# A change to a kernel

A Trainium2 kernel in raw Bass. Each change is traced through the code before it is run; then its result is given, and at the end why.

## The inputs

From the reference program:

~~~python
D_MODEL = 1024
BATCH = 1
SEQ = 512
DEPTH = 2
PLE_DIM = 256
A_HEADS = 8
A_HEAD_DIM = 64
IDX_HEADS = 4
IDX_DIM = 64
TOPK_MAX = 256
B_HEADS = 8
B_NOPE = 64
B_ROPE = 32
B_V = 64
Q_LORA = 384
KV_LORA = 256
C_CH = 512
CONV_W = 31
N_BRANCH = 3
BRANCH_W = 512
FF = (8 * D_MODEL + 3 * 256 - 1) // (3 * 256) * 256
ROPE_THETA = 10000.0
Q_BLOCK = 128
LN_EPS = 1e-5
RMS_EPS = 1e-6
ALPHA = (2 * DEPTH) ** 0.25
OUT_SCALE = (8 * DEPTH) ** -0.25
IN_SIZES = (A_HEADS * A_HEAD_DIM, A_HEAD_DIM, A_HEAD_DIM,
            IDX_HEADS * IDX_DIM, IDX_DIM, IDX_HEADS,
            Q_LORA, KV_LORA, B_ROPE,
            2 * C_CH,
            N_BRANCH * D_MODEL)
IN_SPLITS = tuple(int(v) for v in np.cumsum(IN_SIZES)[:-1])
N_IN = int(sum(IN_SIZES))
kernel_name = "hybrid_dsa_mla_conformer_deepnorm"
_drawn_inputs = setup_inputs
def setup_inputs(seed: int = 0) -> dict:
    key = jax.random.key(seed)
    ks = jax.random.split(key, 24)
    f32 = jnp.float32
    nrm = lambda k, shp, sc: jax.random.normal(k, shp, f32) * sc
    L, D = DEPTH, D_MODEL
    offset = jax.random.randint(ks[2], (BATCH, 1), 0, SEQ, dtype=jnp.int32)
    return {
        "x": nrm(ks[0], (BATCH, SEQ, D), 1.0),
        "p": nrm(ks[1], (DEPTH, BATCH, SEQ, PLE_DIM), 1.0),
        "positions": offset + jnp.arange(SEQ, dtype=jnp.int32)[None, :],
        "w_in": nrm(ks[3], (L, D, N_IN), D ** -0.5),
        "b_gate": nrm(ks[4], (L, N_BRANCH, D), 0.02),
        "q_norm_g": 1.0 + nrm(ks[5], (L, Q_LORA), 0.02),
        "w_uq": nrm(ks[6], (L, Q_LORA, B_HEADS * (B_NOPE + B_ROPE)), Q_LORA ** -0.5),
        "kv_norm_g": 1.0 + nrm(ks[7], (L, KV_LORA), 0.02),
        "w_ukv": nrm(ks[8], (L, KV_LORA, B_HEADS * (B_NOPE + B_V)), KV_LORA ** -0.5),
        "conv_w": nrm(ks[9], (L, CONV_W, C_CH), CONV_W ** -0.5),
        "conv_b": nrm(ks[10], (L, C_CH), 0.02),
        "conv_ln_g": 1.0 + nrm(ks[11], (L, C_CH), 0.02),
        "conv_ln_b": nrm(ks[12], (L, C_CH), 0.02),
        "w_branch": nrm(ks[13], (L, N_BRANCH, BRANCH_W, D), BRANCH_W ** -0.5 * OUT_SCALE),
        "w_out": nrm(ks[14], (L, D, D), D ** -0.5 * OUT_SCALE),
        "ln1_g": 1.0 + nrm(ks[15], (L, D), 0.02),
        "ln1_b": nrm(ks[16], (L, D), 0.02),
        "w_ffn_in": nrm(ks[17], (L, D, 2 * FF), D ** -0.5),
        "w_ffn_out": nrm(ks[18], (L, FF, D), FF ** -0.5 * OUT_SCALE),
        "w_ple_gate": nrm(ks[19], (L, D, D), D ** -0.5),
        "w_ple_proj": nrm(ks[20], (L, PLE_DIM, D), PLE_DIM ** -0.5 * OUT_SCALE),
        "ln2_g": 1.0 + nrm(ks[21], (L, D), 0.02),
        "ln2_b": nrm(ks[22], (L, D), 0.02),
    }
def setup_inputs(seed=0):
    import zlib
    import numpy as np
    out = dict(_drawn_inputs(seed))
    spreads = {}
    factors = {'b_gate': 8.0,
     'q_norm_g': 8.0,
     'w_uq': 3.286,
     'kv_norm_g': 8.0,
     'conv_b': 8.0,
     'conv_ln_g': 8.0,
     'conv_ln_b': 8.0}
    for name, (base, spread) in spreads.items():
        noise = np.random.default_rng([zlib.crc32(name.encode()), seed]).standard_normal(out[name].shape)
        drawn = base * np.exp(spread * noise) if base else spread * noise
        out[name] = __import__('jax').numpy.asarray(drawn.astype(out[name].dtype))
    for name, factor in factors.items():
        out[name] = (out[name] * factor).astype(out[name].dtype)
    return out
~~~

## The kernel

This version passes the check below. Parts that the changes do not touch are left out, as marked.

~~~python
from contextlib import ExitStack
import numpy as np
import concourse.bass as bass
from concourse import mybir
ALU = mybir.AluOpType
ACT = mybir.ActivationFunctionType
F32 = mybir.dt.float32
F32R = mybir.dt.float32r
I32 = mybir.dt.int32
P = 128
D = 1024
S = 512
L = 2
NT = S // P
DK = D // P
PLE = 256
AH, AD = 8, 64
IH, ID = 4, 64
TOPK = min(256, S // 4)
BH, BN, BR, BV = 8, 64, 32, 64
BQ = BN + BR
# ... lines 22 to 24 left out
FF = (8 * D + 3 * 256 - 1) // (3 * 256) * 256
# ... lines 26 to 28 left out
ALPHA = float((2 * L) ** 0.25)
# ... lines 30 to 42 left out
N_IN = C_GATE + 3 * D
# ... lines 44 to 47 left out
GROUP_K = {"idx": DK, "cq": DK, "ckv": DK, "qa": DK, "uq": QL // P, "ukv": KVL // P}
# ... lines 49 to 52 left out
T_GATE = T_U + 6 + 4
# ... lines 54 to 64 left out
assert TILES % 4 == 0
TILE = 1024
LEAD = 3
WS = 4
STAT = (0, 6)
FILL, FILL_BANK = ((3, 0, 0), (6, 3, 9)), (7, 4)
# ... lines 71 to 77 stand in the diff
START = 1
PAR, _at = {}, 0
for _n, _c in (("bg", 3 * DK), ("cw", CK * CW), ("gq", 3), ("gkv", 2), ("cb", CK), ("clg", CK), ("clb", CK),
               ("l1g", DK), ("l1b", DK), ("l2g", DK), ("l2b", DK)):
    PAR[_n] = _at
    _at += _c
NPAR = _at
HALVED = PAR["gq"]
UNITS = 2 * AH * NT
# ... lines 87 to 93 left out
PT = 3 * P
Y_SPLIT = {57 + c: c for c in range(4)}
KA_SLOT = 8
SELECT_ROUNDS, SELECT_FRONT = TOPK // 8, 12
SELECT = [(k, part, qt) for k in range(SELECT_ROUNDS) for part in range(2) for qt in range(NT - 1, 0, -1)]
SELECT_LATE = SELECT[6 * SELECT_FRONT:]
LATE_SLOT = 2
KEEP_SLOT = LATE_SLOT + len(SELECT_LATE) // 2
# ... lines 102 to 118 left out
    steps = [("rope", 0), ("prep", ("B", 0)), ("prep keys", ("B", 0))]
# ... lines 120 to 167 left out
HALF = S // 2
# ... lines 169 to 235 left out
FRONT = [("tile", t) for t in range(T_CONV)] + [("scratch", n) for n in range(4)] + [("tile", T_CONV)]
FRONT += [("scratch", n) for n in range(4, SCRATCH_T)] + [("tile", T_CONV + 1)]
for _q, _after in enumerate(([("tile", T_CONV + 2)], [("first half", T_CONV + 3)], [("tile", T_CONV + 3)])):
    FRONT += [("scratch", SCRATCH_T + IH * _q + _h) for _h in range(IH)] + _after
FRONT += [("tile", t) for t in range(T_U, T_GATE)]
CONV_PLACE = {}
# ... lines 242 to 248 stand in the diff
VS_FI = VS_LN1 + V_LN1
V_FI = NR + NG + 3 * (NS - NG)
VS_LN2 = VS_FI + V_FI
V_LAYER = VS_LN2 + V_LN2
class Steps:
    def __init__(self, engine, semaphore):
        self.engine, self.semaphore, self.base, self.n = engine, semaphore, 0, 0
    def stage(self, base):
        self.base, self.n = base, 0
    def done(self, instruction):
        instruction.then_inc(self.semaphore, 1)
        self.n += 1
    def wait(self, back=0):
        self.engine.wait_ge(self.semaphore, self.base + (self.n - back))
    def end(self, name, n):
        assert self.n == n, f"{name} has {self.n} steps"
def build(nc, x_t, ple_t, pos, freq, weights, params, out):
    with ExitStack() as ctx:
# ... lines 267 to 269 left out
        def sem(name):
            return ctx.enter_context(nc.semaphore(name))
# ... lines 272 to 276 left out
        ident = sb("ident", 73728, [P, P])
        ones_d = sb("ones_d", 74240, [P, P])
# ... lines 279 to 346 left out
        sums = [sb("sums0", A0 + 34816, [P, 2, S]), sb("sums1", A0 + 106496, [P, 2, S])]
        sq = [sb("sq0", A0 + 55296, [P, 2, S]), sb("sq1", A0 + 110592, [P, 2, S])]
# ... lines 349 to 353 left out
        eps_ln = small[:, 24:25]
        warm = small[:, 25:26]
        mean4, var4, scale4 = small[:, 48:52], small[:, 52:56], small[:, 56:60]
# ... lines 357 to 361 left out
        psum = ctx.enter_context(nc.psum_tensor("banks", [P, 8, 512], F32))
# ... lines 363 to 390 left out
        y_high, y_low, branch_out, merged, merged_high, merged_low = (
            sem("y_high"), sem("y_low"), sem("branch_out"), sem("merged"), sem("merged_high"), sem("merged_low"))
        u_ready, shift_sum, shift_ready, shifted, squared, sum_ready, sq_summed = (
            sem("u_ready"), sem("shift_sum"), sem("shift_ready"), sem("shifted"), sem("squared"), sem("sum_ready"),
            sem("sq_summed"))
        scaled, residual_ready = sem("scaled"), sem("residual_ready")
# ... lines 397 to 402 stand in the diff
            sem("mean_copied"), sem("scale_copied"), sem("centered_out"), sem("scaled_out"))
        p_high, p_low, pp_out, gated, h_done, ffn_th, ffn_s, ffn_high = (
            sem("p_high"), sem("p_low"), sem("pp_out"), sem("gated"), sem("h_done"), sem("ffn_th"), sem("ffn_s"),
            sem("ffn_high"))
        raw2_loaded = [sem("raw2_loaded0"), sem("raw2_loaded1")]
        x_raw = sem("x_raw")
# ... lines 409 to 418 left out
        vec = sem("vec")
# ... lines 420 to 445 left out
        block = ctx.enter_context(nc.Block())
        @block.sync
        def _(sp):
# ... lines 449 to 466 left out
            for layer in range(L):
# ... lines 468 to 481 left out
        @block.gpsimd
        def _(pool):
            nc.gpsimd.memset(ident[:], 0.0).then_inc(zeroed, 1)
            nc.gpsimd.memset(causal[:], 0.0).then_inc(zeroed, 1)
            nc.gpsimd.memset(ones_d[:], 1.0 / D).then_inc(consts_ready, 1)
            nc.gpsimd.memset(eps_ln, LN_EPS).then_inc(consts_ready, 1)
# ... lines 488 to 490 left out
            nc.gpsimd.affine_select(out=ident[:], in_=ident[:], compare_op=ALU.not_equal, fill=1.0, base=0,
# ... lines 492 to 494 left out
            def low(t, first):
                pool.wait_ge(hi_ready, first + (t + 1))
                nc.gpsimd.tensor_tensor(wl[:, t % WS, :], wraw[:, t % 2, :], wh[:, t % WS, :].bitcast(F32),
                                        ALU.subtract).then_inc(lo_ready, 1)
            pool.wait_ge(hi_ready, 1)
            nc.gpsimd.tensor_tensor(wl[:, 0, FIRST:TILE], wraw[:, 0, FIRST:TILE], wh[:, 0, FIRST:TILE].bitcast(F32),
                                    ALU.subtract).then_inc(lo_ready, 1)
# ... lines 502 to 518 left out
            def add_blocks(total, block, layer, j, ready, base, done):
# ... lines 520 to 522 left out
                nc.gpsimd.tensor_tensor(total[:], block(0) if j == 1 else total[:], block(j), ALU.add).then_inc(done, 1)
            for layer in range(L):
# ... lines 525 to 570 left out
                for _, (what, n) in FFN_POOL:
                    kind, j = FFN_UNITS[n]
                    pool.wait_ge(unit_high, layer * NU + (n + 1))
                    nc.gpsimd.tensor_tensor(ring(wl, n), raw_unit(kind, j), ring(wh, n).bitcast(F32),
                                            ALU.subtract).then_inc(a11_low if kind == "a11" else lo_ready, 1)
                tiles(layer, T_FO, TILES)
            pool.wait_ge(u_ready, L * 16 + 2)
            pool.wait_ge(mean_copied, 1)
            for j in POOL_OUT:
                nc.gpsimd.tensor_tensor(u[:, j], u[:, j], sq[1][:, 0], ALU.subtract).then_inc(centered_out, 1)
            pool.wait_ge(scale_copied, 1)
            for k, j in enumerate(POOL_OUT):
                pool.wait_ge(centered_out, k + 1)
                nc.gpsimd.tensor_tensor(u[:, j], u[:, j], sq[1][:, 1], ALU.mult).then_inc(scaled_out, 1)
# ... lines 585 to 596 left out
        @block.scalar
        def _(act):
# ... lines 599 to 604 left out
            nc.scalar.activation(warm, eps_ln, ACT.Copy).then_inc(warmed, 1)
            def high(t, first):
                act.wait_ge(tile_used, first + (max(t - WS + 1, 0) + START))
                act.wait_ge(raw_loaded[t % 2], 16 * (first // TILES * RAWS + raw_count(t)))
                nc.scalar.activation(wh[:, t % WS, :], wraw[:, t % 2, :], ACT.Copy).then_inc(hi_ready, 1)
            def gate(t, first, bank, dst, bias, done):
                act.wait_ge(tile_used, first + (t + 1 + START))
                nc.scalar.activation(dst, psum[:, bank, :], ACT.Tanh, scale=0.5, bias=bias).then_inc(done, 1)
            def attention(layer, first):
# ... lines 614 to 616 left out
                def rope_keys():
                    arrived("rope", 0)
                    bank = BANK_AT[("rope", 0, "")]
                    nc.scalar.activation(k_h[BN:BQ, 0, :], psum[BN:BQ, bank, :], ACT.Copy).then_inc(rope_high, 1)
                    nc.scalar.activation(k_h[BN:BQ, 1, :], psum[BN:BQ, bank, :], ACT.Copy).then_inc(turn_out, 1)
                def prepare(which):
# ... lines 623 to 628 left out
                    if mixer == "A":
                        nc.scalar.activation(q_h[0:AD, n % 2, :], psum[0:AD, bank, :], ACT.Copy)
                        nc.scalar.activation(q_l[AD:P, n % 2, :], psum[AD:P, bank, :], ACT.Copy).then_inc(turn_out, 1)
                    else:
                        nc.scalar.activation(q_h[0:BQ, n % 2, :], psum[0:BQ, bank, :], ACT.Copy).then_inc(turn_out, 1)
                def prepare_keys(which):
# ... lines 635 to 637 left out
                    nc.scalar.activation(k_h[0:BN, n % 2, :], psum[0:BN, bank, :], ACT.Copy).then_inc(turn_out, 1)
                    nc.scalar.activation(ukv_r[:, :, n * P:n * P + BN], ukv[:, :, n * P + BN:n * P + P],
                                         ACT.Copy).then_inc(v_high, 1)
                def exponentials(n):
                    w = width(n % NT)
                    act.wait_ge(masked, units + (n + 1))
                    nc.scalar.activation(pbuf[:, n % 3, 0:w], pbuf[:, n % 3, 0:w], ACT.Exp, scale=-1.0,
                                         bias=nmax[:, n % 4:n % 4 + 1],
                                         accum_out=psums[:, n % 8:n % 8 + 1]).then_inc(exp_ready, 1)
                def probabilities(n):
                    p = pbuf[:, n % 3, 0:width(n % NT)]
                    act.wait_ge(rinv_ready, units + (n + 1))
                    nc.scalar.activation(p, p, ACT.Copy, scale=rinv[:, n % 2:n % 2 + 1]).then_inc(prob_ready, 1)
                def turned_probabilities(n):
# ... lines 652 to 657 left out
                    nc.scalar.activation(dst, src, ACT.Copy).then_inc(turn_out, 1)
                def value_part(hd):
# ... lines 660 to 663 left out
                    nc.scalar.activation(low_part[own, :], psum[other, BANK_AT[("value", hd, "")], :],
                                         ACT.Copy).then_inc(part_out, 1)
                for kind, n in STEPS:
# ... lines 667 to 687 left out
                    if kind == "slot" and n == KA_SLOT:
                        nc.scalar.activation(ka_h[:], ka_t[:], ACT.Copy).then_inc(ka_high, 1)
                        nc.scalar.activation(idx_r[:, :, G_VA - AD:G_VA], h_idx[:, :, G_VA:G_VA + AD],
                                             ACT.Copy).then_inc(va_high, 1)
                    if kind == "slot" and n in Y_SPLIT:
# ... lines 693 to 696 left out
                        nc.scalar.activation(yh[1][:, c], yb[:, c], ACT.Copy).then_inc(y_high, 1)
            def squares(layer, n, j):
# ... lines 699 to 701 left out
                else:
                    act.wait_ge(u_ready, x0 + (j + 1 + 2))
                if j >= 3:
                    act.wait_ge(sq_summed, layer * 14 + (7 * n + (j - 2 if j <= IN_BANK else j - 1)))
                dst = sums[n][:, 1] if j == 0 else sq[n][:, j % 2] if j < IN_BANK else psum[:, 0, :]
                nc.scalar.activation(dst, u[:, j], ACT.Square).then_inc(squared, 1)
# ... lines 708 to 715 stand in the diff
                                     bias=column(("l1b", "l2b")[n], j)).then_inc(x_high, 1)
            def biased(layer, j):
                act.wait_ge(x_ready, layer * 16 + (DK + j + 1))
                nc.scalar.activation(u[:, j], u[:, j], ACT.Identity, bias=column("l1b", j)).then_inc(x_raw, 1)
            def input_high(j):
                act.wait_ge(x_loaded[j], 16)
                nc.scalar.activation(xh[:, j], u[:, j], ACT.Copy).then_inc(x_high, 1)
            act.wait_ge(raw_loaded[0], 16)
            nc.scalar.activation(wh[:, 0, 0:FIRST], wraw[:, 0, 0:FIRST], ACT.Copy).then_inc(first_high, 1)
            input_high(0)
            nc.scalar.activation(wh[:, 0, FIRST:TILE], wraw[:, 0, FIRST:TILE], ACT.Copy).then_inc(hi_ready, 1)
# ... lines 727 to 734 left out
            for layer in range(L):
                first = layer * TILES
                for kind, n in FRONT:
                    if kind == "first half":
                        continue
                    if kind == "tile":
# ... lines 741 to 752 left out
                        if n in tile_group:
                            g, k = tile_group[n]
                            name, ncol, _, tiles = TOKEN_GROUPS[g]
                            if k == tiles - 1:
                                act.wait_ge(tile_used, first + (n + 1 + START))
                                for b in range(NT):
                                    nc.scalar.activation(group_dst[name][:, b, col[g]:col[g] + ncol],
                                                         psum[:, 4 * (g % 2) + b, 0:ncol],
                                                         ACT.Copy).then_inc(group_out, 1)
# ... lines 762 to 766 left out
                        if n == 5:
                            act.wait_ge(roped_idx, layer * 2 + 2)
                            for w, c in ((0, G_KI), (1, G_KA)):
                                src = h_idx[:, :, c:c + AD].unsqueeze(2).to_broadcast([P, NT, 2, AD])
                                nc.scalar.activation(kdup[:, w].rearrange("p t (r d) -> p t r d", r=2), src,
                                                     ACT.Copy).then_inc(dup_ready, 1)
                        if n in (7, 9):
                            src, c, nn = (h_cq, QL, 0) if n == 7 else (h_ckv, KVL, NT)
                            for b in range(NT):
                                act.wait_ge(group_out, layer * OUTS + (8 if n == 7 else 12))
                                act.wait_ge(ssq_ready, layer * 8 + (nn + b + START))
                                nc.scalar.activation(relu[:, 0, 0:c], src[:, b, 0:c], ACT.Square,
                                                     accum_out=ssq[:, nn + b:nn + b + 1]).then_inc(ssq_ready, 1)
                        if n == 11:
                            act.wait_ge(var_rms, layer * 2 + 2)
                            nc.scalar.activation(rms, rms, ACT.Sqrt).then_inc(sd_rms, 1)
                    else:
                        bank = n % 4
                        act.wait_ge(scratch_ready, layer * SCRATCH + (n + 1))
                        if n < 4:
                            dst = (qi_t[:, 0], qi_t[:, 1], ki_t[:], ka_t[:])[n]
                            nc.scalar.activation(dst, psum[:, bank, :], ACT.Copy).then_inc(scratch_act, 1)
                        elif n < SCRATCH_T:
                            if n == 4:
                                act.wait_ge(par_loaded, layer * 16 + 16)
                            nc.scalar.activation(ch[:, n - 4], psum[:, bank, :], ACT.Copy,
                                                 scale=column("gq", n - 4)).then_inc(scratch_act, 1)
                        else:
# ... lines 795 to 797 left out
                            nc.scalar.activation(relu[:, k % 2, 0:w], psum[:, bank, 0:w], ACT.Relu,
                                                 scale=ID ** -0.5).then_inc(scratch_act, 1)
                attention(layer, first)
                act.wait_ge(value_out, layer * HEADS + HEADS)
                for c in range(4):
                    nc.scalar.activation(yh[0][:, c], ya[:, c], ACT.Copy).then_inc(y_high, 1)
                for j in range(CK):
                    act.wait_ge(centered_c, layer * CK + (j + 1))
                    nc.scalar.activation(csq[:, j], conv(j), ACT.Square).then_inc(squared_c, 1)
                def swish(j):
                    if j < CK:
# ... lines 809 to 811 left out
                        nc.scalar.activation(th_z[j % 2][:], conv(j), ACT.Tanh, scale=0.5).then_inc(th_ready, 1)
                    if j >= 1:
                        act.wait_ge(y2_ready, layer * CK + j)
                        nc.scalar.activation(yh[2][:, j - 1], conv(j - 1), ACT.Copy, scale=0.5).then_inc(y_high, 1)
                for q in range(12):
                    high(T_BR + q + LEAD, first)
                    if q == 1:
                        act.wait_ge(stat_ready, layer * 2 + 2)
                        nc.scalar.activation(rstd_c[:], psum[:, 1, :], ACT.Sqrt, scale=float(D // CC),
                                             bias=eps_ln).then_inc(sd_c, 1)
# ... lines 822 to 824 left out
                    if q >= 8:
                        for c in range(2):
                            n = 2 * (q - 8) + c
                            act.wait_ge(merged, layer * DK + (n + 1))
                            nc.scalar.activation(mh[:, n], gb[:, n], ACT.Copy, scale=0.5).then_inc(merged_high, 1)
                act.wait_ge(ple_loaded, layer * 16 + 16)
                act.wait_ge(tile_used, first + (T_OUT + START))
                nc.scalar.activation(ph[:], praw[:], ACT.Copy).then_inc(p_high, 1)
                def scale(j):
                    if j >= 4:
                        act.wait_ge(residual_ready, layer * DK + (j - 3))
                    nc.scalar.activation(psum[:, 4 + j % 4, :], xh[:, j].bitcast(F32), ACT.Copy,
                                         scale=ALPHA).then_inc(scaled, 1)
                act.wait_ge(branch_out, layer * 24 + 24)
                for j in range(4):
                    scale(j)
                for k in range(DK):
                    high(T_OUT + k + LEAD, first)
                    for j in {0: (4, 5), 2: (6, 7)}.get(k, ()):
                        scale(j)
                    for j in range(3) if k == 4 else (3, 4) if k == 5 else range(k - 1, k) if k > 5 else ():
                        squares(layer, 0, j)
                squares(layer, 0, DK - 1)
                deviation(layer, 0)
                high(T_PP + LEAD, first)
                def embedding_out(q):
                    act.wait_ge(tile_used, first + (T_PP + q + 1 + START))
                    for c in range(2):
                        nc.scalar.activation(pp[:, 2 * q + c], psum[:, 4 + 2 * (q % 2) + c, :], ACT.Copy,
                                             scale=0.5).then_inc(pp_out, 1)
# ... lines 855 to 864 left out
                def ffn(what, n):
                    at = layer * NS
                    used = layer * NU + 1
                    if what == "high":
# ... lines 869 to 883 left out
                        nc.scalar.activation(ring(wh, n), raw_unit(kind, j), ACT.Copy).then_inc(unit_high, 1)
# ... lines 885 to 889 left out
                    elif what == "t high":
                        act.wait_ge(t_made, layer * T_MADE[T4] + T_MADE[n])
                        nc.scalar.activation(t_hi[:, n], t_raw[:, n], ACT.Copy,
                                             scale=-1.0 if n in (T2, T4) else 1.0).then_inc(t_high, 1)
                    elif what == "gate":
                        gate(T_R + 2 * n, first, R_BANKS[n][0], th[:, n, :], 0.0, ffn_th)
                    elif what == "hidden high":
                        act.wait_ge(ffn_s, layer * NR + (n + 1))
                        nc.scalar.activation(hh[:, n, :], th[:, n, :], ACT.Copy, scale=0.5).then_inc(ffn_high, 1)
                    elif what == "m1":
# ... lines 900 to 902 left out
                        nc.scalar.activation(m1[:], psum[:, A_BANK[n % 2], 0:HALF], ACT.Copy).then_inc(m1_copied, 1)
                    elif what == "m7":
# ... lines 905 to 907 left out
                        nc.scalar.activation(m7[:], psum[:, E_BANK, 0:HALF], ACT.Copy).then_inc(m7_copied, 1)
                    elif what == "u2":
# ... lines 910 to 912 left out
                        nc.scalar.activation(u2[:], psum[:, A_BANK[n % 2], 0:HALF], ACT.Copy).then_inc(u2_copied, 1)
                    elif what == "th first" and n < NG:
                        act.wait_ge(c11_ready, at + (n + 1))
                        act.wait_ge(c21_ready, at + (n + 1))
                        nc.scalar.activation(psum[:, G_BANK, :], psum[:, G_BANK, :], ACT.Tanh,
                                             scale=0.5).then_inc(th_first, 1)
                    elif what == "th second" and n < NG:
                        act.wait_ge(c22_ready, at + (n + 1))
                        act.wait_ge(unit_used, used + UNIT_AT[("s4", n)])
                        nc.scalar.activation(psum[:, A_BANK[n % 2], :], psum[:, A_BANK[n % 2], :], ACT.Tanh,
                                             scale=0.5).then_inc(th_second, 1)
                    elif what == "th first":
# ... lines 925 to 927 left out
                        nc.scalar.activation(th_half[0], psum[:, G_BANK, 0:HALF], ACT.Tanh,
                                             scale=0.5).then_inc(th_first, 1)
                    elif what == "high first":
# ... lines 931 to 934 left out
                        nc.scalar.activation(hh[:, n - NG + NR, 0:HALF], psum[:, G_BANK, 0:HALF], ACT.Copy,
                                             scale=-0.5).then_inc(high_first, 1)
                    elif what == "th second":
                        act.wait_ge(unit_used, used + UNIT_AT[("s4", n)])
                        nc.scalar.activation(th_half[1], psum[:, A_BANK[n % 2], 0:HALF], ACT.Tanh,
                                             scale=0.5).then_inc(th_second, 1)
                    elif what == "high second":
                        act.wait_ge(product_second, at + (n + 1))
                        nc.scalar.activation(hh[:, n - NG + NR, HALF:S], psum[:, A_BANK[n % 2], 0:HALF], ACT.Copy,
                                             scale=-0.5).then_inc(high_second, 1)
                def high_tile(t):
                    act.wait_ge(raw_loaded[t % 2], 16 * (layer * RAWS + raw_count(t)))
                    nc.scalar.activation(wh[:, t % WS, :], wraw[:, t % 2, :], ACT.Copy).then_inc(hi_ready, 1)
# ... lines 948 to 950 left out
                for k in range(PARTS * DK):
                    if k == 0:
                        ffn("tile", LEAD)
                    elif T_FO + k + LEAD < TILES or layer < L - 1:
                        high(T_FO + k + LEAD, first)
                    for j in SQUARES_AT.get(k, ()):
                        squares(layer, 1, j)
                squares(layer, 1, DK - 1)
                deviation(layer, 1)
                if layer < L - 1:
                    high(LEAD, first + TILES)
# ... lines 962 to 971 stand in the diff
                            ins = nc.scalar.activation(u[:, j], u[:, j], ACT.Identity, scale=column("l2g", j),
                                                       bias=column("l2b", j))
                        else:
                            act.wait_ge(z_ready, layer * 16 + (DK + j + 1))
                            ins = nc.scalar.activation(u[:, j], u[:, j], ACT.Identity, bias=column("l2b", j))
                        ins.then_inc(z_full, 1)
        @block.tensor
        def _(pe):
# ... lines 980 to 985 left out
            def project(t, first, src_h, src_l, nk, outs, ready=None, ks=None, waits=True):
# ... lines 987 to 992 left out
                for c, bank in enumerate(outs):
                    for k in ks:
                        if ready is not None and c == 0:
                            ready(k)
                        last = three(psum[:, bank, :], h[:, k, c * P:c * P + P], lw[:, k, c * P:c * P + P],
                                     src_h[:, k], src_l[:, k], k == 0, k == nk - 1)
                if ks[-1] == nk - 1:
                    last.then_inc(tile_used, 1)
            def group(t, layer, first):
# ... lines 1002 to 1018 left out
                for kk in range(min(nk, GROUP_K[name] - nk * part)):
# ... lines 1020 to 1024 left out
                    for b in range(NT):
# ... lines 1026 to 1029 left out
                        last = nc.tensor.matmul(o, tl_, h[:, kk], start=False, stop=(k == GROUP_K[name] - 1))
                last.then_inc(tile_used, 1)
            def scratch(n, layer):
# ... lines 1033 to 1043 left out
                if n < SCRATCH_T:
                    for b in range(NT):
# ... lines 1046 to 1053 left out
                        last = nc.tensor.transpose(psum[:, n % 4, b * P:b * P + P], src, ident[:])
                else:
                    qt, h = logit(n)
                    rows = slice(ID * (h % 2), ID * (h % 2) + ID)
                    last = nc.tensor.matmul(psum[:, n % 4, 0:width(qt)], qi_t[rows, h // 2, qt * P:qt * P + P],
                                            ki_t[rows, 0:width(qt)], start=True, stop=True)
                last.then_inc(scratch_ready, 1)
            def attention(layer, first):
# ... lines 1062 to 1073 left out
                def turn_blocks(kind, n, part, blocks, rows):
                    bank = bank_for(kind, n, part)
                    for b, src in enumerate(blocks):
                        last = nc.tensor.transpose(psum[0:rows, bank, b * P:b * P + P], src, ident[:])
                    last.then_inc(turned, 1)
# ... lines 1079 to 1106 left out
                def value(hd):
# ... lines 1108 to 1118 left out
                    for i, (b, pt) in enumerate(passes):
                        v = ukv_r[:, b, hd * P:hd * P + P] if hd < BH else idx_r[:, b, G_VA - AD:G_VA + AD]
                        last = nc.tensor.matmul(psum[:, bank, P * b:S], v, pt[:, (PT + P) * b:PT * b + S],
                                                start=(i == 0), stop=(i == len(passes) - 1))
                    last.then_inc(value_ready, 1)
                pe.wait_ge(roped_u, layer * 2 + 2)
                for kind, n in STEPS:
                    if kind == "part":
# ... lines 1127 to 1132 left out
                        last = three(psum[:, 6 + t % 2, :], wh[:, (T_GATE + t) % WS, c], wl[:, (T_GATE + t) % WS, c],
                                     xh[:, k], xl[:, k], k == 0, k == DK - 1)
                        if k == DK - 1:
                            last.then_inc(tile_used, 1)
# ... lines 1137 to 1152 left out
            def down(t, part, first, bank, start, stop):
                arrived(t, first)
                blocks = min(DK, FK - part * DK)
                for b in range(blocks):
                    k, c = part * DK + b, slice(b * P, b * P + P)
                    last = three(psum[:, bank, :], wh[:, t % WS, c], wl[:, t % WS, c], hh[:, k], hl[:, k],
                                 start and b == 0, stop and b == blocks - 1)
                last.then_inc(tile_used, 1)
            def shift(layer, n):
                pe.wait_ge(shift_sum, layer * 2 + (n + 1))
                nc.tensor.matmul(psum[:, 0, :], ones_d[:], sums[n][:, 0], start=True, stop=True).then_inc(shift_ready, 1)
            def fill(n, bank):
# ... lines 1165 to 1189 stand in the diff
                if c == 0:
                    arrived(T_PP + q, first)
                    if q == 0:
                        pe.wait_ge(p_low, layer + 1)
                    if q >= 2:
                        pe.wait_ge(pp_out, layer * DK + 2 * (q - 1))
                h = wh[:, q % WS, 0:4 * P].rearrange("p (k n) -> p k n", k=2)
                lw = wl[:, q % WS, 0:4 * P].rearrange("p (k n) -> p k n", k=2)
                for k in range(2):
                    last = three(psum[:, 4 + 2 * (q % 2) + c, :], h[:, k, c * P:c * P + P], lw[:, k, c * P:c * P + P],
                                 ph[:, k], pl[:, k], k == 0, k == 1)
                if c == 1:
                    last.then_inc(tile_used, 1)
# ... lines 1203 to 1205 left out
            for _ in range(14):
                nc.tensor.matmul(psum[:, 7, 0:P], ones_d[:], ident[:], start=True, stop=True)
            pe.sem_inc(passed, 1)
            for layer in range(L):
# ... lines 1210 to 1230 left out
                nc.tensor.matmul(psum[:, 0, :], ones_d[:], conv_sum[:], start=True, stop=True).then_inc(stat_ready, 1)
                for q in range(12):
# ... lines 1233 to 1237 left out
                    if q == 2:
                        pe.wait_ge(csq_added, layer * (CK - 1) + (CK - 1))
                        nc.tensor.matmul(psum[:, 1, :], ones_d[:], csq_sum[:], start=True,
# ... lines 1241 to 1250 left out
                def side_by_side(t, bank, src_h, src_l, ready):
                    for c in range(2):
                        arrived(t + c, first)
                    for kk in range(DK):
                        ready(kk)
                        cols = slice(kk * P, kk * P + P)
                        for c in range(2):
                            last = three(psum[:, bank + c, :], wh[:, (t + c) % WS, cols], wl[:, (t + c) % WS, cols],
                                         src_h[:, kk], src_l[:, kk], kk == 0, kk == DK - 1)
                            if kk == DK - 1:
                                last.then_inc(tile_used, 1)
# ... lines 1262 to 1283 left out
                def unit(i):
# ... lines 1285 to 1321 left out
                    for k in range(KH):
# ... lines 1323 to 1327 left out
                        last = three(psum[:, bank, 0:HALF], ring(wh, i)[:, c], ring(wl, i)[:, c], tok_h, tok_l,
# ... lines 1329 to 1346 left out
        def _(dve):
# ... lines 1348 to 1421 left out
            def attention(layer, last_conv_input):
                units, turns = layer * UNITS, layer * TURNS
                acc = psum[:, 5, :]
                def mask(n):
                    qt = n % NT
                    w = width(qt)
                    bias = causal[:, S - w:S] if n < UNITS // 2 or qt == 0 else keep_bias[:, wide(qt):wide(qt) + w]
                    scale = BQ ** -0.5 if n < UNITS // 2 else AD ** -0.5
# ... lines 1430 to 1458 left out
                def tap(j, k):
# ... lines 1460 to 1468 left out
                    else:
                        steps.wait(back=0)
# ... lines 1471 to 1474 left out
                def lows(kind, which):
                    if kind == "rope":
                        bank = BANK_AT[("rope", 0, "")]
                        dve.wait_ge(turn_out, turns + (TURN_AT[("rope", 0, "")] + 1))
                        for b in range(2):
                            ins = v.tensor_tensor(k_l[BN:BQ, b, :], psum[BN:BQ, bank, :],
                                                  k_h[BN:BQ, b, :].bitcast(F32), ALU.subtract)
# ... lines 1482 to 1487 left out
                    if mixer == "A":
                        v.tensor_tensor(q_h[AD:P, n % 2, :], psum[0:AD, bank, :], q_h[0:AD, n % 2, :].bitcast(F32),
                                        ALU.subtract)
                        v.tensor_tensor(q_l[0:AD, n % 2, :], psum[AD:P, bank, :], q_l[AD:P, n % 2, :].bitcast(F32),
                                        ALU.subtract).then_inc(qk_low, 1)
                        return
                    rows, hi, lo = (BQ, q_h, q_l) if part == "q" else (BN, k_h, k_l)
                    v.tensor_tensor(lo[0:rows, n % 2, :], psum[0:rows, bank, :], hi[0:rows, n % 2, :].bitcast(F32),
                                    ALU.subtract).then_inc(qk_low, 1)
                    if part == "k" and n == 0:
                        dve.wait_ge(v_high, layer * BH + 1)
                        v.tensor_tensor(ukv_r[:, :, BN:P], ukv[:, :, BN:P], ukv_r[:, :, 0:BN].bitcast(F32),
                                        ALU.subtract).then_inc(v_first, 1)
# ... lines 1501 to 1506 left out
                steps.wait()
                for slot in range(UNITS + NORM_LAG):
# ... lines 1509 to 1514 left out
                    late = SELECT_LATE[k:k + 2] if k >= 0 else []
# ... lines 1516 to 1531 left out
                steps.end("V_ATTN", V_ATTN)
            def norm(layer, n, start, tile):
                x0, g, b = layer * 16 + 8 * n, ("l1g", "l2g")[n], ("l1b", "l2b")[n]
                last = n == 1 and layer == L - 1
                total, squares = sums[n][:, 0], sums[n][:, 1]
# ... lines 1537 to 1541 left out
                def add_square(j):
# ... lines 1543 to 1545 left out
                    block = sq[n][:, j % 2] if j < IN_BANK else psum[:, 0, :]
                    v.tensor_tensor(squares, squares, block, ALU.add).then_inc(sq_summed, 1)
                start(0)
                start(1)
                for j in range(4):
                    arrive(j)
                    if j == 1:
                        dve.wait_ge(u_ready, x0 + (2 + 2))
                        v.tensor_tensor(total, u[:, 0], u[:, 1], ALU.add).then_inc(shift_sum, 1)
# ... lines 1555 to 1568 left out
                steps.done(v.scalar_tensor_tensor(in_bank, psum[:, 0, :], -8.0, total, ALU.mult, ALU.add))
                dve.wait_ge(shifted, layer * 8 + (4 * n + 4))
                for j in range(2, DK):
# ... lines 1572 to 1575 left out
                    steps.wait()
                    if j < DK - 1:
                        steps.done(v.tensor_tensor(in_bank, in_bank, u[:, j], ALU.add))
                    else:
                        v.tensor_tensor(total, total, psum[:, 2 + j % 2, :], ALU.add).then_inc(sum_ready, 1)
                    if j == DK - 2:
                        steps.wait()
# ... lines 1583 to 1611 stand in the diff
                    if j < mine:
                        if last and j == 1:
                            dve.wait_ge(scale_copied, 1)
                        if j >= EARLY:
                            steps.wait(back=min(EARLY - 1, mine - 1 - j))
                        v.scalar_tensor_tensor(u[:, j], u[:, j], column(g, j), scale, ALU.mult,
                                               ALU.mult).then_inc(z_ready, 1)
                        if j + EARLY < mine:
                            center(j + EARLY)
                    i = j - (n == 0)
                    if 0 <= i < DK and not last:
                        dve.wait_ge(x_high, x0 + (DK + i + 1))
                        v.scalar_tensor_tensor(xl[:, i], u[:, i], column(b, i), xh[:, i].bitcast(F32), ALU.add,
                                               ALU.subtract).then_inc(x_ready, 1)
            dve.sem_inc(passed, 1)
            for layer in range(L):
# ... lines 1628 to 1639 left out
                rope(h_cq[:, :, QL:QL + BR].unsqueeze(2), 1, BR // 2, AD // 2, key_rope.unsqueeze(2), roped_u,
# ... lines 1641 to 1645 left out
                steps.done(v.reciprocal(rms, rms))
                steps.wait()
# ... lines 1648 to 1658 left out
                def c_lows(n):
                    dve.wait_ge(scratch_act, layer * SCRATCH + (n + 1))
                    v.scalar_tensor_tensor(cl[:, n - 4], psum[:, n % 4, :], column("gq", n - 4),
                                           ch[:, n - 4].bitcast(F32), ALU.mult, ALU.subtract).then_inc(c_low, 1)
# ... lines 1663 to 1691 left out
                steps.wait()
# ... lines 1693 to 1702 left out
                steps.wait()
                steps.end("V_FRONT", V_FRONT)
# ... lines 1705 to 1709 left out
                for j in range(CK):
                    v.scalar_tensor_tensor(conv(j), psum[:, 0, :], -float(D // CC), conv(j), ALU.mult,
                                       ALU.add).then_inc(centered_c, 1)
                for c in range(4):
                    dve.wait_ge(y_high, layer * 12 + (5 + c))
                    v.tensor_tensor(yl[0][:, c], ya[:, c], yh[0][:, c].bitcast(F32), ALU.subtract).then_inc(y_low, 1)
                def branch(q):
# ... lines 1717 to 1733 left out
                    if br == 2:
                        for c in range(2):
                            n = 2 * pair + c
                            dve.wait_ge(merged_high, layer * DK + (n + 1))
                            v.scalar_tensor_tensor(ml[:, n], gb[:, n], 0.5, mh[:, n].bitcast(F32), ALU.mult,
                                                   ALU.subtract).then_inc(merged_low, 1)
                def standardise(j):
                    steps.done(v.tensor_tensor(conv(j), conv(j), rstd_c[:], ALU.mult))
                    steps.wait()
# ... lines 1743 to 2007 left out
~~~

## The check

Each version is built for the chip and then run in the instruction-level simulator with its race detector on. The run must end, and the outputs must be finite and agree with the reference within bounds. A version can fail by a data race, a semaphore race, a deadlock, NaN or inf, wrong values, a read of memory that it has not written, or a refusal by the build. The simulator fills memory that was never written with NaN and refuses most reads of bytes that still belong to an earlier tile. The race detector takes semaphore waits and drains, with what follows from them, as order. Queue order serves between TensorE's matmuls and transposes, except in the row-tile case below; on another engine it does not order a compute instruction's write after an earlier compute instruction's read, whatever the distance. It also counts as data races, when nothing orders them, two engines on one PSUM bank and 32-partition quadrant, reads included; two matmuls from different row tiles of one tiling mode into one bank and quadrant; and two Pool instructions in which different Q7 cores both read or both write the same 16 partitions, the cores being counted from each operand's start partition. A wait on an engine's compute instruction covers its earlier compute instructions. Most reads of SBUF or PSUM bytes last written under another tensor's name are refused, padding included.

## Change 1, to the kernel above

~~~diff
--- before.py
+++ after.py
@@ -71,7 +71,7 @@
 FIRST = 452
 POOL_OUT = (7, 6)
 OUT_ORDER = (0, 1, 7, 2, 6, 3, 4, 5)
-EARLY = 2
+EARLY = 1
 SQUARES_AT = {4 * PARTS + 1: (0, 1), 4 * PARTS + 2: (2,), 5 * PARTS: (3, 4), 6 * PARTS: (5,), 7 * PARTS: (6,)}
 IN_BANK = 5
 TOTAL_BANK = (6, 5)
@@ -242,7 +242,7 @@
 for _j in range(CK):
     for _v in range(2):
         CONV_PLACE[(T_CONV if _j < 2 else T_U + 2) + 2 * _j + _v] = (_j, _v)
-V_FRONT, V_ATTN, V_CONV, V_LN1, V_LN2 = 127 - len(SELECT_LATE), 109 + len(SELECT_LATE), 5, 22, 22
+V_FRONT, V_ATTN, V_CONV, V_LN1, V_LN2 = 127 - len(SELECT_LATE), 109 + len(SELECT_LATE), 5, 19, 19
 VS_ATTN = V_FRONT
 VS_CONV = VS_ATTN + V_ATTN
 VS_LN1 = VS_CONV + V_CONV
@@ -397,6 +397,7 @@
         mean_ready, sq_ready, var_ready, warmed, sd_ready, diag_ready, spread, mean_spread = (
             sem("mean_ready"), sem("sq_ready"), sem("var_ready"), sem("warmed"), sem("sd_ready"), sem("diag_ready"),
             sem("spread"), sem("mean_spread"))
+        mean_squared = sem("mean_squared")
         z_ready, x_high, x_ready, z_full = (
             sem("z_ready"), sem("x_high"), sem("x_ready"), sem("z_full"))
         mean_copied, scale_copied, centered_out, scaled_out = (
@@ -708,8 +709,12 @@
             def deviation(layer, n):
                 act.wait_ge(warmed, layer * 2 + (n + 1 + START))
                 nc.scalar.activation(warm, eps_ln, ACT.Sqrt).then_inc(warmed, 1)
+                act.wait_ge(mean_spread, layer * 2 + (n + 1))
+                nc.scalar.activation(sums[n][:, 0], psum[:, STAT[n] + 1, :], ACT.Square).then_inc(mean_squared, 1)
+                if n == 1 and layer == L - 1:
+                    nc.scalar.activation(sq[1][:, 0], psum[:, STAT[1] + 1, :], ACT.Copy).then_inc(mean_copied, 1)
                 act.wait_ge(var_ready, layer * 2 + (n + 1))
-                nc.scalar.activation(var4, var4, ACT.Sqrt, bias=eps_ln).then_inc(sd_ready, 1)
+                nc.scalar.activation(sums[n][:, 1], sums[n][:, 1], ACT.Sqrt, bias=eps_ln).then_inc(sd_ready, 1)
             def norm_high(layer, n, j):
                 act.wait_ge(z_ready, layer * 16 + (8 * n + j + 1))
                 nc.scalar.activation(xh[:, j], u[:, j], ACT.Identity,
@@ -962,10 +967,8 @@
                     for j in range(DK):
                         norm_high(layer, 1, j)
                 else:
-                    act.wait_ge(mean_spread, layer * 2 + 2)
-                    nc.scalar.activation(sq[1][:, 0], psum[:, STAT[1], :], ACT.Copy).then_inc(mean_copied, 1)
                     act.wait_ge(z_ready, layer * 16 + (DK + 1))
-                    nc.scalar.activation(sq[1][:, 1], psum[:, STAT[1] + 1, :], ACT.Copy).then_inc(scale_copied, 1)
+                    nc.scalar.activation(sq[1][:, 1], psum[:, STAT[1], :], ACT.Copy).then_inc(scale_copied, 1)
                     for j in OUT_ORDER:
                         if j in POOL_OUT:
                             act.wait_ge(scaled_out, POOL_OUT.index(j) + 1)
@@ -1165,25 +1168,17 @@
                 for _ in range(n):
                     nc.tensor.matmul(psum[:, bank, 0:P], ones_d[:], ident[:], start=True, stop=True)
             def norm(layer, n, before=None, between=None):
-                mean, scale, by_mean, by_square = [psum[:, b, :] for b in (STAT[n], STAT[n] + 1, STAT[n] + 1, 2)]
-                def by_token(bank, block):
-                    for b in range(NT):
-                        last = nc.tensor.matmul(bank[:, b:b + 1], block[:, b * P:b * P + P], ones_d[:, 0:1], start=True,
-                                                stop=True)
-                    return last
+                mean, mean_square = psum[:, STAT[n] + 1, :], psum[:, STAT[n], :]
                 if before is not None:
                     before()
                 fill(FILL[n][0], FILL_BANK[n])
                 pe.wait_ge(sum_ready, layer * 2 + (n + 1))
-                by_token(by_mean, sums[n][:, 0]).then_inc(mean_ready, 1)
+                nc.tensor.matmul(mean, ones_d[:], sums[n][:, 0], start=True, stop=True).then_inc(mean_spread, 1)
                 pe.wait_ge(sq_summed, layer * 14 + 7 * (n + 1))
-                by_token(by_square, sums[n][:, 1]).then_inc(sq_ready, 1)
-                nc.tensor.matmul(mean, ones_d[:], sums[n][:, 0], start=True, stop=True).then_inc(mean_spread, 1)
+                nc.tensor.matmul(mean_square, ones_d[:], sums[n][:, 1], start=True, stop=True).then_inc(sq_ready, 1)
                 if between is not None:
                     between()
                 fill(FILL[n][1], FILL_BANK[n])
-                pe.wait_ge(diag_ready, layer * 2 + (n + 1))
-                nc.tensor.matmul(scale, ones_d[:], sums[n][:, 1], start=True, stop=True).then_inc(spread, 1)
                 if layer < L - 1 or n == 0:
                     fill(FILL[n][2], FILL_BANK[n])
             def embedding(q, c, layer, first):
@@ -1583,29 +1578,19 @@
                         steps.done(v.tensor_tensor(total, in_bank, u[:, DK - 1], ALU.add))
                     for k in {4: (1, 2, 3), 5: (4,), 6: (5, 6), 7: (7,)}.get(j, ()):
                         add_square(k)
-                mean, scale, by_mean, by_square = [psum[:, b, :] for b in (STAT[n], STAT[n] + 1, STAT[n] + 1, 2)]
+                mean, scale = psum[:, STAT[n] + 1, :], psum[:, STAT[n], :]
                 def center(j):
                     steps.done(v.tensor_tensor(u[:, j], u[:, j], mean, ALU.subtract))
-                dve.wait_ge(mean_ready, layer * 2 + (n + 1))
-                steps.done(v.tensor_copy(mean4, by_mean[:, 0:NT]))
-                steps.wait()
-                steps.done(v.tensor_tensor(scale4, mean4, mean4, ALU.mult))
-                steps.wait()
-                dve.wait_ge(sq_ready, layer * 2 + (n + 1))
-                v.tensor_tensor(var4, by_square[:, 0:NT], scale4, ALU.subtract).then_inc(var_ready, 1)
-                dve.wait_ge(sd_ready, layer * 2 + (n + 1))
-                steps.done(v.reciprocal(scale4, var4))
-                steps.wait()
-                v.scalar_tensor_tensor(squares.rearrange("p (t x) -> p t x", t=NT),
-                                       ident[:].unsqueeze(1).to_broadcast([P, NT, P]), float(D),
-                                       scale4.unsqueeze(2).to_broadcast([P, NT, P]), ALU.mult,
-                                       ALU.mult).then_inc(diag_ready, 1)
                 dve.wait_ge(mean_spread, layer * 2 + (n + 1))
                 mine = DK - len(POOL_OUT) if last else DK
                 if last:
                     dve.wait_ge(mean_copied, 1)
-                for j in range(EARLY):
-                    center(j)
+                dve.wait_ge(sq_ready, layer * 2 + (n + 1))
+                dve.wait_ge(mean_squared, layer * 2 + (n + 1))
+                v.tensor_tensor(squares, scale, total, ALU.subtract).then_inc(var_ready, 1)
+                center(0)
+                dve.wait_ge(sd_ready, layer * 2 + (n + 1))
+                v.reciprocal(scale, squares).then_inc(spread, 1)
                 steps.wait()
                 dve.wait_ge(spread, layer * 2 + (n + 1))
                 for j in range(DK + 1):
~~~

### Trace

1. Hunks in order.
 - `EARLY` 2→1: how many `center` blocks run ahead in `norm`.
 - `V_LN1, V_LN2` 22→19: step totals on `vec`.
 - New semaphore `mean_squared`.
 - ACT `deviation`: waits `mean_spread`, squares bank `STAT[n]+1` into `sums[n][:, 0]`, copies the mean to `sq[1][:, 0]` for the last norm, then a full-width Sqrt in place on `sums[n][:, 1]`.
 - ACT tail: the mean copy is gone, and the scale copy reads bank `STAT[1]`=6.
 - PE `norm`: two [128,512] matmuls, mean to bank `STAT[n]+1` and mean square to bank `STAT[n]`; the `mean_ready` and `diag_ready` traffic and the third matmul are gone.
 - DVE `norm`: subtract, `center(0)`, reciprocal into PSUM; the per-token `mean4/scale4/var4` path is gone.

2. Step count. Removed `steps.done` calls: the `tensor_copy`, the `scale4` product and the reciprocal, three in all. The new reciprocal increments `spread`, and the subtract increments `var_ready`. Centers: `center(0)`, then `center(j + 1)` while j+1<8, so 8 as before (2 early plus 6). 22−3=19, which agrees with the constants. In the last norm `mine`=6 gives 6 centers in both versions, and whatever the left-out end check does with that is shifted by the same three.

3. `EARLY`=1 in the loop. At j=0, `center(0)` was followed by `steps.wait()`, so u[0] is complete. Then z for u[0] and `center(1)`. At j=1, `steps.wait(back=min(0, 6))`=0 waits for `center(1)`. At j=7, back=min(0,0)=0, and `center(7)` was issued after z of j=6. For the last norm at j=5, back=min(0,0)=0. No negative count, and every z read of u[j] waits for its own center.

4. PE banks. n=0: mean in bank 1, mean square in bank 0. n=1: 7 and 6. Could either bank still be in use by another engine? Bank `STAT[n]+1` previously took `by_mean` at the same point, after `sum_ready`, on all 128 partitions, and bank `STAT[n]` took the mean after `sq_summed`. For n=0, bank 0 also held squares 5, 6, 7 (`psum[:, 0, :]`). The wait `sq_summed, layer * 14 + 7 * (n + 1)` means all seven additions have read them, and those additions followed the ACT writes. `FILL_BANK` is 7 for n=0 and 4 for n=1, so no fill touches the statistics. `embedding` uses banks 4 to 7, clear of 0 and 1.

5. Matmul operands: `ones_d` and `sums[n]` are both fp32, 512 output columns, one bank. `ones_d` holds 1/D, so the result is the mean over 1024 features on every partition. The Trainium skill's PSUM page allows up to 512 fp32 per matmul, exactly met.

6. ACT Square overwrites `sums[n][:, 0]`, which the mean matmul streams. `.then_inc(mean_spread, 1)` sits on that matmul and ACT waits for it, so the read has finished. DVE's last write of `total` carries `sum_ready`, which PE waited on. Ordered through PE. The PSUM read is of bank 1 or 7 while PE may be writing bank 0 or 6: different banks. DVE may be in `add_square(7)` on bank 0 at that time, again another bank than 1 or 7.

7. Last norm: the early copy to `sq[1][:, 0]`. Who read it last? `add_square(4)` at j=5, since `block = sq[n][:, j % 2]` for j<5. `sum_ready` is issued at j=7, later on DVE, and `mean_spread` follows from it. Also ACT's square 7 waited `sq_summed` 7n+6. No write over a live read. Pool then begins sooner: `mean_copied` now arrives before the square root. It writes u[7], then u[6]. ACT's squares of both are earlier on ACT, so covered by `mean_copied`; DVE's sums of both precede `sum_ready`. Closed.

8. DVE chain. `v.tensor_tensor(squares, scale, total, ALU.subtract)`: one PSUM input, one SBUF input, legal. Waits: `sq_ready` (the matmul wrote `scale` and finished reading `squares`), `mean_squared` (`total` now holds mean²). Its write to `squares` follows `add_square(7)` by way of `sq_summed` and PE. ACT's Sqrt waits `var_ready`. DVE waits `sd_ready`, then reciprocal reads SBUF and writes fp32 to PSUM, which VectorE may do. Its overwrite of the mean square follows the subtract through `var_ready` and `sd_ready`. z waits `spread`, which that reciprocal increments.

9. Simultaneous ACT and DVE on one bank. `center(0)` reads bank 1 or 7 after `mean_squared`, and in the last norm after `mean_copied` too, so both ACT reads are done. Sqrt is SBUF only. In the tail ACT reads bank 6 after `z_ready` layer*16+9, the first z of n=1. DVE's instruction then is `center(1)`, on bank 7; the z at j=1 waits `scale_copied`. Then `center` on 7 and z on 6 run with ACT away. No collision.

10. Values. variance = E[u²]−mean²; Sqrt adds `eps_ln`; reciprocal gives 1/sd, the same for each token on all partitions. The old form built diag(D/sd) against 1/D, the same number. Pool multiplies by `sq[1][:, 1]`, now from bank 6, where the scale lives, and subtracts `sq[1][:, 0]` from bank 7, the mean. The swap is consistent everywhere printed.

11. Removed blocks and deadlock. Increments of `mean_ready` and `diag_ready` are gone, and their printed waits (DVE, PE) went with them. Other waits on them could only be in left-out lines; none is printed. ACT's new wait on `mean_spread` needs `sum_ready`; PE's next wait, `sq_summed`, needs squares queued on ACT before `deviation`. `mean_copied` precedes the wait for `var_ready`, and DVE waits it before the subtract: no cycle. `spread` still counts once per norm.

12. PE no longer stops at `diag_ready`. Could it overrun the scale bank? Bank 0 is now read to z 7 where earlier the mean there was read to `center(7)`. Bank 1 was the one read to z 7. Layer 1's first group fills banks 0 to 3, and its blocks come from `xh`, which follows `z_ready`; the second group's banks 4 to 7 come after all eight blocks. The feed-forward bank waits after n=0 are left out, as are the waits of whatever later shares the bytes of `sums[n]`, whose last reader is now DVE's reciprocal instead of PE's matmul. In the printed lines that reader signals `spread`, and every z follows it.

13. Weighing: no printed fault. The riskiest new access is the reciprocal's write into the mean-square bank; `dve.wait_ge(sd_ready, ...)` and `dve.wait_ge(spread, ...)` close it on both sides. The residue is an unseen reuse of `sums[n]` or bank 0 guarded only by PE progress, a possible race. The forecast is a pass.

Verdict before the run: it passes the check (chance of passing: 82 in 100).

### Result

The version passed the check.

## Why change 1 passed

A near version failed with a data race:

~~~text
PsumBankConflict: PSUM bank conflict (core 0): Activation READ(banks) and the earlier DVE READ(banks) both use PSUM bank 1, partitions 0-31, and nothing orders them: the earlier instruction is DVE instruction #717 and engine Activation is only synchronized with DVE instructions through #715.
Prior Instruction I-19253 : DVE TensorTensor wait:S[mean_spread]>=1 out=[dt.float32@sb_u_115_set:[[4096, 128], [1, 512]]] in=[dt.float32@sb_u_115_set:[[4096, 128], [1, 512]], dt.float32@banks_set+512:[[4096, 128], [1, 512]]] op=AluOpType.subtract  update:S[vec]++1
[cut]
~~~

From that version to this one:

~~~diff
--- before.py
+++ after.py
@@ -72,5 +72,5 @@
 POOL_OUT = (7, 6)
 OUT_ORDER = (0, 1, 7, 2, 6, 3, 4, 5)
-EARLY = 2
+EARLY = 1
 SQUARES_AT = {4 * PARTS + 1: (0, 1), 4 * PARTS + 2: (2,), 5 * PARTS: (3, 4), 6 * PARTS: (5,), 7 * PARTS: (6,)}
 IN_BANK = 5
@@ -712,4 +712,6 @@
                 act.wait_ge(mean_spread, layer * 2 + (n + 1))
                 nc.scalar.activation(sums[n][:, 0], psum[:, STAT[n] + 1, :], ACT.Square).then_inc(mean_squared, 1)
+                if n == 1 and layer == L - 1:
+                    nc.scalar.activation(sq[1][:, 0], psum[:, STAT[1] + 1, :], ACT.Copy).then_inc(mean_copied, 1)
                 act.wait_ge(var_ready, layer * 2 + (n + 1))
                 nc.scalar.activation(sums[n][:, 1], sums[n][:, 1], ACT.Sqrt, bias=eps_ln).then_inc(sd_ready, 1)
@@ -966,6 +968,4 @@
                         norm_high(layer, 1, j)
                 else:
-                    act.wait_ge(mean_spread, layer * 2 + 2)
-                    nc.scalar.activation(sq[1][:, 0], psum[:, STAT[1] + 1, :], ACT.Copy).then_inc(mean_copied, 1)
                     act.wait_ge(z_ready, layer * 16 + (DK + 1))
                     nc.scalar.activation(sq[1][:, 1], psum[:, STAT[1], :], ACT.Copy).then_inc(scale_copied, 1)
@@ -1586,9 +1586,8 @@
                 if last:
                     dve.wait_ge(mean_copied, 1)
-                center(0)
                 dve.wait_ge(sq_ready, layer * 2 + (n + 1))
                 dve.wait_ge(mean_squared, layer * 2 + (n + 1))
                 v.tensor_tensor(squares, scale, total, ALU.subtract).then_inc(var_ready, 1)
-                center(1)
+                center(0)
                 dve.wait_ge(sd_ready, layer * 2 + (n + 1))
                 v.reciprocal(scale, squares).then_inc(spread, 1)
~~~

The weakest place is the mean bank, `STAT[n] + 1`, which now has two readers on different engines: ACT's Square into `sums[n][:, 0]` and DVE's `center`. Both are released by `mean_spread`.

In this version `dve.wait_ge(mean_squared, layer * 2 + (n + 1))` stands before `center(0)`, so ACT's read is complete before DVE touches the bank.

The near version had `center(0)` above that wait. Its message names DVE #717, a subtract that waited `S[mean_spread]>=1` and read `banks_set+512`. That is `center(0)` in layer 0, n=0, on bank 1. The Activation instruction is cut off; it is likely the Square, which had waited for nothing later on DVE.

The deciding rule is printed in the check and the message: two engines on one PSUM bank and quadrant need an order, reads included. The Trainium skill's PSUM page says the same of the chip.

In the last norm a second line matters. DVE waits `mean_copied` before the subtract that raises `var_ready`, so the copy must precede ACT's wait for `var_ready`, as it does inside `deviation`. By its printed lines the near version copied only after `deviation`, a circular wait (not run). The old kernel's mean copy had no such cycle, since DVE raised `var_ready` before waiting for `mean_copied`.

The trace in hindsight. Step 9 decided it: "`center(0)` reads bank 1 or 7 after `mean_squared`" is the order whose absence failed the near version. Step 11 closed the other real risk, `mean_copied` ahead of `var_ready`.

Recounted: three step increments removed, 22−3=19; `back` is 0 at j=1, 5 and 7; seven square additions per norm.

Step 12 rested on left-out lines for later users of `sums[n]` and banks 0 and 1, as did part of step 11 for waits on the removed increments. The pass settles those doubts for the simulator only. No second fault was named.

To carry over. When an engine newly reads a PSUM bank that another engine also reads, check that one of them waits on the other's completion, not only on the matmul that filled the bank. When such a wait is moved earlier, check that the instruction it needs is not queued behind a wait on the mover's own later work.
